# A change to a kernel

A Trainium2 kernel in raw Bass for eight cores. Each change is traced through the code before it is run; then its result is given, and at the end why.

## The reference

~~~python
import jax, jax.numpy as jnp
from jax import lax
import numpy as np
D_MODEL = 1024
BATCH = 32
SEQ = 2048
DEPTH = 2
N_Q_HEADS = 8
N_KV_HEADS = 2
HEAD_DIM = 64
WINDOW = 128
ATTN_BLOCK = 128
ATTN_WIDTH = N_Q_HEADS * HEAD_DIM
KV_WIDTH = N_KV_HEADS * HEAD_DIM
CONV_WIDTH = D_MODEL - ATTN_WIDTH
CONV_KERNEL = 31
IN0_WIDTH = ATTN_WIDTH + 2 * KV_WIDTH + 2 * CONV_WIDTH
POOL_WINDOWS = (2, 4, 8, 16)
POOL_WIDTH = D_MODEL // 2
POOL_GROUP = POOL_WIDTH // len(POOL_WINDOWS)
SGU_WIDTH = D_MODEL - POOL_WIDTH
SGU_HEADS = 4
SGU_HEAD_DIM = SGU_WIDTH // SGU_HEADS
SGU_CHUNK = 128
IN1_WIDTH = POOL_WIDTH + 2 * SGU_WIDTH
D_FF = -(-(8 * D_MODEL) // (3 * 256)) * 256
N_EVEN = (DEPTH + 1) // 2
N_ODD = DEPTH // 2
EPS = 1e-5
kernel_name = "hybrid_swa_conformer_pool_sgu"
def rms_norm(x, g):
    xf = x.astype(jnp.float32)
    y = xf * lax.rsqrt(jnp.mean(xf * xf, axis=-1, keepdims=True) + EPS)
    return (y * g.astype(jnp.float32)).astype(x.dtype)
def layer_norm(x, g, b):
    xf = x.astype(jnp.float32)
    mu = jnp.mean(xf, axis=-1, keepdims=True)
    var = jnp.mean(jnp.square(xf - mu), axis=-1, keepdims=True)
    y = (xf - mu) * lax.rsqrt(var + EPS)
    return (y * g.astype(jnp.float32) + b.astype(jnp.float32)).astype(x.dtype)
def sliding_window_attention(q, k, v, sinks):
    B, S = q.shape[0], q.shape[1]
    nb = S // ATTN_BLOCK
    G = N_Q_HEADS // N_KV_HEADS
    qb = q.reshape(B, nb, ATTN_BLOCK, N_KV_HEADS, G, HEAD_DIM)
    kb = k.reshape(B, nb, ATTN_BLOCK, N_KV_HEADS, HEAD_DIM)
    vb = v.reshape(B, nb, ATTN_BLOCK, N_KV_HEADS, HEAD_DIM)
    def with_prev(t):
        prev = jnp.pad(t, ((0, 0), (1, 0), (0, 0), (0, 0), (0, 0)))[:, :-1]
        return jnp.concatenate([prev, t], axis=2)
    kw, vw = with_prev(kb), with_prev(vb)
    logits = jnp.einsum('bnqkgd,bnskd->bnkgqs', qb, kw).astype(jnp.float32) * (HEAD_DIM ** -0.5)
    qi = jnp.arange(ATTN_BLOCK)[:, None]
    r = jnp.arange(2 * ATTN_BLOCK)[None, :]
    dist = qi + ATTN_BLOCK - r
    band = (dist >= 0) & (dist < WINDOW)
    key_pos = jnp.arange(nb)[:, None, None] * ATTN_BLOCK + r[None] - ATTN_BLOCK
    mask = band[None] & (key_pos >= 0)
    logits = jnp.where(mask[None, :, None, None], logits, -jnp.inf)
    sink = sinks.astype(jnp.float32).reshape(1, 1, N_KV_HEADS, G, 1, 1)
    m = jnp.maximum(jnp.max(logits, axis=-1, keepdims=True), sink)
    p = jnp.exp(logits - m)
    probs = p / (jnp.sum(p, axis=-1, keepdims=True) + jnp.exp(sink - m))
    out = jnp.einsum('bnkgqs,bnskd->bnqkgd', probs.astype(v.dtype), vw)
    return out.reshape(B, S, ATTN_WIDTH)
def conformer_conv(c, conv_w, conv_b, ln_g, ln_b):
    a, gate = jnp.split(c, 2, axis=-1)
    h = a * jax.nn.sigmoid(gate)
    h = lax.conv_general_dilated(
        h, conv_w[:, None, :].astype(h.dtype), window_strides=(1,),
        padding=[(CONV_KERNEL - 1, 0)],
        dimension_numbers=('NWC', 'WIO', 'NWC'),
        feature_group_count=CONV_WIDTH) + conv_b
    h = layer_norm(h, ln_g, ln_b)
    return jax.nn.silu(h)
def multiscale_pool(z, w_pool, scale):
    S = z.shape[1]
    zf = z.astype(jnp.float32)
    cs = jnp.cumsum(zf, axis=1)
    t = jnp.arange(S)
    outs = []
    for g, w in enumerate(POOL_WINDOWS):
        lo, hi = g * POOL_GROUP, (g + 1) * POOL_GROUP
        c = cs[..., lo:hi]
        prev = jnp.pad(c, ((0, 0), (w, 0), (0, 0)))[:, :S]
        cnt = jnp.minimum(t + 1, w).astype(jnp.float32)[:, None]
        pooled = (c - prev) / cnt - zf[..., lo:hi]
        outs.append(jnp.einsum('bsc,cd->bsd', pooled.astype(z.dtype), w_pool[g]))
    return jnp.concatenate(outs, axis=-1) * scale
def chunked_spatial_gating(z, ln_g, ln_b, w_s, b_s):
    B, S = z.shape[0], z.shape[1]
    u, v = jnp.split(jax.nn.gelu(z), 2, axis=-1)
    v = layer_norm(v, ln_g, ln_b)
    nc = S // SGU_CHUNK
    vc = v.reshape(B, nc, SGU_CHUNK, SGU_HEADS, SGU_HEAD_DIM)
    causal = jnp.tril(jnp.ones((SGU_CHUNK, SGU_CHUNK), dtype=bool))
    w = jnp.where(causal[None], w_s, jnp.zeros_like(w_s))
    mixed = jnp.einsum('gts,bcsgh->bctgh', w, vc) + b_s.T[None, None, :, :, None]
    return u * mixed.reshape(B, S, SGU_WIDTH)
def swiglu(h, w_gate, w_up, w_down):
    return (jax.nn.silu(h @ w_gate) * (h @ w_up)) @ w_down
def setup_inputs(seed: int = 0) -> dict:
    key = jax.random.key(seed)
    ks = jax.random.split(key, 24)
    f32 = jnp.float32
    def nrm(k, shape, s):
        return jax.random.normal(k, shape, f32) * s
    def gain(k, shape):
        return 1.0 + 0.02 * jax.random.normal(k, shape, f32)
    return {
        'x': jax.random.normal(ks[0], (BATCH, SEQ, D_MODEL), f32),
        'mix_norm': gain(ks[1], (DEPTH, D_MODEL)),
        'a_w_in': nrm(ks[2], (N_EVEN, D_MODEL, IN0_WIDTH), D_MODEL ** -0.5),
        'a_b_in': nrm(ks[3], (N_EVEN, IN0_WIDTH), 0.02),
        'a_sinks': nrm(ks[4], (N_EVEN, N_Q_HEADS), 1.0),
        'a_conv_w': nrm(ks[5], (N_EVEN, CONV_KERNEL, CONV_WIDTH), CONV_KERNEL ** -0.5),
        'a_conv_b': nrm(ks[6], (N_EVEN, CONV_WIDTH), 0.02),
        'a_cln_g': gain(ks[7], (N_EVEN, CONV_WIDTH)),
        'a_cln_b': nrm(ks[8], (N_EVEN, CONV_WIDTH), 0.02),
        'a_w_out': nrm(ks[9], (N_EVEN, D_MODEL, D_MODEL), D_MODEL ** -0.5),
        'c_w_in': nrm(ks[10], (N_ODD, D_MODEL, IN1_WIDTH), D_MODEL ** -0.5),
        'c_w_pool': nrm(ks[11], (N_ODD, len(POOL_WINDOWS), POOL_GROUP, POOL_GROUP), POOL_GROUP ** -0.5),
        'c_pool_scale': gain(ks[12], (N_ODD, POOL_WIDTH)),
        'c_sln_g': gain(ks[13], (N_ODD, SGU_WIDTH)),
        'c_sln_b': nrm(ks[14], (N_ODD, SGU_WIDTH), 0.02),
        'c_w_s': nrm(ks[15], (N_ODD, SGU_HEADS, SGU_CHUNK, SGU_CHUNK), SGU_CHUNK ** -0.5),
        'c_b_s': gain(ks[16], (N_ODD, SGU_HEADS, SGU_CHUNK)),
        'c_w_out': nrm(ks[17], (N_ODD, D_MODEL, D_MODEL), D_MODEL ** -0.5),
        'ffn_norm': gain(ks[18], (DEPTH, D_MODEL)),
        'ffn_w_gate': nrm(ks[19], (DEPTH, D_MODEL, D_FF), D_MODEL ** -0.5),
        'ffn_w_up': nrm(ks[20], (DEPTH, D_MODEL, D_FF), D_MODEL ** -0.5),
        'ffn_w_down': nrm(ks[21], (DEPTH, D_FF, D_MODEL), D_FF ** -0.5),
        'final_norm': gain(ks[22], (D_MODEL,)),
    }
def reference(x, mix_norm, a_w_in, a_b_in, a_sinks, a_conv_w, a_conv_b, a_cln_g, a_cln_b, a_w_out,
              c_w_in, c_w_pool, c_pool_scale, c_sln_g, c_sln_b, c_w_s, c_b_s, c_w_out,
              ffn_norm, ffn_w_gate, ffn_w_up, ffn_w_down, final_norm):
    B, S = x.shape[0], x.shape[1]
    h = x
    for i in range(DEPTH):
        j = i // 2
        hn = rms_norm(h, mix_norm[i])
        if i % 2 == 0:
            z = hn @ a_w_in[j] + a_b_in[j]
            q = z[..., :ATTN_WIDTH].reshape(B, S, N_Q_HEADS, HEAD_DIM)
            k = z[..., ATTN_WIDTH:ATTN_WIDTH + KV_WIDTH].reshape(B, S, N_KV_HEADS, HEAD_DIM)
            v = z[..., ATTN_WIDTH + KV_WIDTH:ATTN_WIDTH + 2 * KV_WIDTH].reshape(B, S, N_KV_HEADS, HEAD_DIM)
            c = z[..., ATTN_WIDTH + 2 * KV_WIDTH:]
            attn = sliding_window_attention(q, k, v, a_sinks[j])
            conv = conformer_conv(c, a_conv_w[j], a_conv_b[j], a_cln_g[j], a_cln_b[j])
            h = h + jnp.concatenate([attn, conv], axis=-1) @ a_w_out[j]
        else:
            z = hn @ c_w_in[j]
            pool = multiscale_pool(z[..., :POOL_WIDTH], c_w_pool[j], c_pool_scale[j])
            sgu = chunked_spatial_gating(z[..., POOL_WIDTH:], c_sln_g[j], c_sln_b[j], c_w_s[j], c_b_s[j])
            h = h + jnp.concatenate([pool, sgu], axis=-1) @ c_w_out[j]
        h = h + swiglu(rms_norm(h, ffn_norm[i]), ffn_w_gate[i], ffn_w_up[i], ffn_w_down[i])
    return rms_norm(h, final_norm)
~~~

## The kernel

This version passes the check below. Parts that the changes do not touch are left out, as marked.

~~~python
import numpy as np
import concourse.bass as bass
import concourse.mybir as mybir
from concourse.bass_utils import run_bass_kernel_spmd
F32 = mybir.dt.float32
BF = mybir.dt.bfloat16
AF = mybir.ActivationFunctionType
ALU = mybir.AluOpType
AX = mybir.AxisListType
NCORES = 8
D = 1024
KD = 8
NF = 22
ST = 512
NB = 4
EPS = 1e-5
SLAB = 4096
RF = 5
RM = 2
NDIAG = 32
LOOK = 6
PE_MARGIN = 0.8
NDSEM = 8
C_GMIX0, C_GMIX1, C_GFFN0, C_GFFN1 = 0, 8, 16, 24
C_BIN = 32
C_CONVW = 46
C_CONVB = 170
C_CLNG = 174
C_CLNB = 178
C_PSCALE = 182
C_SINK = 186
C_SLNG = 194
NCOL = 198
K_IDENT = 0
K_MASK = 128
K_TRIL = 640
K_POOL = 768
NCST = 768 + 1536
B_SLNB, B_BV, B_GFIN = 0, 512, 640
NBC = 1664
def _esize(dt):
    return 2 if dt == BF else 4
class Op:
    __slots__ = ("id", "stream", "emit", "deps", "sig", "cnt", "dma", "dsem", "dval", "tag", "cost", "lat", "succ",
                 "nrem", "ready", "fin", "table", "prio")
class Prog:
    STREAMS = ("pe", "act", "dve", "pool", "sp")
    def __init__(self):
        self.nc = bass.Bass("TRN2", target_bir_lowering=False)
        self.ops = []
        self.streams = {s: [] for s in self.STREAMS}
        self.track = {}
        self.ndma = {s: 0 for s in self.STREAMS}
        self.dma_ops = {s: [] for s in self.STREAMS}
        self.out_dmas = []
        self.tag = "M"
        self.ranks = (0.0, 0.0)
        self.frozen = set()
        self.pebuf = []
    @staticmethod
    def _rng(ap):
        t = ap.tensor
        es = _esize(ap.dtype)
        dims = ap.ap
        space = str(ap.space)
        if "DRAM" in space.upper() or "HBM" in space.upper():
            lo = ap.offset
            ext = 0
            for (stp, cnt) in dims:
                ext += (cnt - 1) * abs(stp)
            return (t.name, lo * es, (lo + ext + 1) * es, 0, 128, 0, 0, 0)
        pstep, pcnt = dims[0]
        p0 = ap.start_partition()
# ... lines 74 to 77 left out
        if "PSUM" in space.upper():
            b0 = (lo * es) // 2048
            b1 = ((lo + ext + 1) * es + 2047) // 2048
            return ("~psum", b0 * 2048, b1 * 2048, 0, 128, 0, 0, 0)
        S = a = L = 0
        free = [(abs(stp), cnt) for (stp, cnt) in dims[1:] if cnt > 1 and stp != 0]
        if len(free) > 1:
            big = max(stp for stp, cnt in free)
            inner = sum((cnt - 1) * stp for stp, cnt in free if stp < big) + 1
            if inner < big and (lo % big) + inner <= big:
                S, a, L = big * es, (lo % big) * es, inner * es
        return (t.name, lo * es, (lo + ext + 1) * es, p0, p0 + pcnt, S, a, L)
    @staticmethod
    def _hit(r, lo, hi, p0, p1, S, a, L):
        if not (r[0] < hi and lo < r[1] and r[2] < p1 and p0 < r[3]):
            return False
        rS, ra, rL = r[7]
        if S and rS:
# ... lines 96 to 98 left out
        if S or rS:
            if S:
                s_, x0, xl, c0, c1 = S, a, L, r[0], r[1]
            else:
                s_, x0, xl, c0, c1 = rS, ra, rL, lo, hi
            m = c0 % s_
            n = c1 - c0
            if m + n <= s_:
                return x0 < m + n and m < x0 + xl
        return True
    @staticmethod
    def _covers(lo, hi, p0, p1, S, a, L, r):
        if not (lo <= r[0] and r[1] <= hi and p0 <= r[2] and r[3] <= p1):
            return False
        if not S:
            return True
        rS, ra, rL = r[7]
        if rS == S:
            return a <= ra and ra + rL <= a + L
        m = r[0] % S
        return a <= m and m + (r[1] - r[0]) <= a + L
    def pe(self, item, reads, write, cost):
        self.pebuf.append((item, reads, write, cost))
# ... lines 122 to 134 left out
        def emit(e, buf=buf):
            first = None
            ins = None
            for it, rd, w, c in buf:
                ins = it(e)
            return ins
        self.add("pe", emit, rr=reads, ww=writes, cost=sum(c for _, _, _, c in buf))
    def add(self, stream, emit, reads=(), writes=(), dma=False, is_out=False, cost=0.1, lat=0.0, table=None, rr=None,
            ww=None):
        if stream != "pe":
            self.flush()
        op = Op()
        op.id = len(self.ops)
        op.stream = stream
        op.emit = emit
        op.deps = set()
        op.sig = False
        op.cnt = 0
        op.dma = dma
        op.dsem = None
        op.dval = 0
        op.tag = self.tag
        op.prio = self.ranks[0] if stream == "pe" else self.ranks[1]
        op.cost = cost
        op.lat = lat
        op.table = table
        if dma:
            n = self.ndma[stream]
            self.ndma[stream] = n + 1
            op.dsem = n % NDSEM
            op.dval = 16 * (n // NDSEM + 1)
            if n >= NDSEM:
                op.deps.add(self.dma_ops[stream][n - NDSEM].id)
            self.dma_ops[stream].append(op)
            if is_out:
                self.out_dmas.append(op)
        if rr is None:
            rr = [self._rng(a) for a in reads if a is not None]
            ww = [self._rng(a) for a in writes if a is not None]
        for (name, lo, hi, p0, p1, S, a, L) in rr:
            excl = name == "~psum"
            for rec in self.track.get(name, ()):
                if (rec[5] or (excl and rec[6][0] != stream)) and self._hit(rec, lo, hi, p0, p1, S, a, L):
                    op.deps.add(rec[4])
        for (name, lo, hi, p0, p1, S, a, L) in ww:
            assert name not in self.frozen or stream == "pool", name
            for rec in self.track.get(name, ()):
                if self._hit(rec, lo, hi, p0, p1, S, a, L):
                    op.deps.add(rec[4])
        op.deps.discard(op.id)
        ekey = (stream, dma and op.id)
        for (name, lo, hi, p0, p1, S, a, L) in ww:
            lst = self.track.setdefault(name, [])
            lst[:] = [r for r in lst if not self._covers(lo, hi, p0, p1, S, a, L, r)]
            lst.append((lo, hi, p0, p1, op.id, True, ekey, (S, a, L)))
        for (name, lo, hi, p0, p1, S, a, L) in rr:
            if name in self.frozen:
                continue
            lst = self.track.setdefault(name, [])
            lst.append((lo, hi, p0, p1, op.id, False, ekey, (S, a, L)))
        self.ops.append(op)
        return op
    SEM = 0.12
    def schedule(self):
        ops = self.ops
        for op in ops:
            op.succ = []
            op.nrem = len(op.deps)
            op.ready = 0.0
            op.fin = None
        for op in ops:
            for d in op.deps:
                ops[d].succ.append(op)
        free = {s: 0.0 for s in self.STREAMS}
        cand = {s: [] for s in self.STREAMS}
        order = {s: [] for s in self.STREAMS}
        table = [None]
        dfree = [0.0]
        for op in ops:
            if op.nrem == 0:
                cand[op.stream].append(op)
        left = len(ops)
        while left:
            best = None
            bt = 0.0
            for s in self.STREAMS:
                c = cand[s]
                if not c:
                    continue
                t = min(o.ready for o in c)
                if t < free[s]:
                    t = free[s]
                if best is None or t < bt:
                    best, bt = s, t
            c = cand[best]
            pick = None
            for o in c:
                if o.ready <= bt and (pick is None or (o.prio, o.id) < (pick.prio, pick.id)):
                    pick = o
            c.remove(pick)
            dur = pick.cost
            if pick.table is not None and pick.table != "any":
                if table[0] is None or table[0] not in pick.table:
                    dur += 1.28
                    table[0] = pick.table[0]
                elif len(pick.table) == 1:
                    table[0] = pick.table[0]
            if pick.dma:
                st = max(dfree[0], bt)
                dfree[0] = st + dur
                pick.fin = st + dur + pick.lat
                free[best] = bt + 0.1
            else:
                free[best] = bt + dur
                pick.fin = bt + dur + pick.lat
            order[best].append(pick)
            left -= 1
            for o in pick.succ:
                if o.stream == best and not pick.dma:
                    r = pick.fin if best != "pe" else bt + dur
                else:
                    r = pick.fin + self.SEM + (PE_MARGIN if o.stream == "pe" else 0.0)
                if r > o.ready:
                    o.ready = r
                o.nrem -= 1
                if o.nrem == 0:
                    cand[o.stream].append(o)
        self.streams = order
        return max(free.values())
    def emit_all(self, block, sems, dsems):
        self.flush()
        self.model_end = self.schedule()
        ops = self.ops
        for op in ops:
            for d in op.deps:
                dop = ops[d]
                if not dop.dma:
                    if dop.stream == "pe" and op.stream == "pe" and not op.dma:
                        continue
                    dop.sig = True
        for s in self.STREAMS:
            c = 0
            for op in self.streams[s]:
                if (not op.dma) and op.sig:
                    c += 1
                    op.cnt = c
        nwaits = {s: 0 for s in self.STREAMS}
        def run_stream(s, eng):
            seen = {}
            for op in self.streams[s]:
                waits = {}
                for d in op.deps:
                    dop = ops[d]
                    if dop.dma:
                        key = ("d", dop.stream, dop.dsem)
                        val = dop.dval
                    else:
                        if dop.stream == "pe" and s == "pe" and not op.dma:
                            continue
                        key = ("c", dop.stream)
                        val = dop.cnt
                    if waits.get(key, 0) < val:
                        waits[key] = val
                for key, val in waits.items():
                    if seen.get(key, 0) >= val:
                        continue
                    seen[key] = val
                    sem = dsems[key[1]][key[2]] if key[0] == "d" else sems[key[1]]
                    eng.wait_ge(sem, val)
                    nwaits[s] += 1
                ins = op.emit(eng)
                if op.dma:
                    ins.then_inc(dsems[s][op.dsem], 16)
                elif op.sig:
                    ins.then_inc(sems[s], 1)
            if s == "sp":
                fin = {}
                for op in self.out_dmas:
                    key = (op.stream, op.dsem)
                    fin[key] = max(fin.get(key, 0), op.dval)
                for (st_, di), val in fin.items():
                    eng.wait_ge(dsems[st_][di], val)
        @block.tensor
        def _(e):
            run_stream("pe", e)
        @block.scalar
        def _(e):
            run_stream("act", e)
        @block.vector
        def _(e):
            run_stream("dve", e)
        @block.gpsimd
        def _(e):
            run_stream("pool", e)
        @block.sync
        def _(e):
            run_stream("sp", e)
        self.nwaits = nwaits
def perm_q():
    idx = np.zeros(512, dtype=np.int64)
    for c in range(4):
        for half in range(2):
            for d in range(64):
                idx[c * 128 + half * 64 + d] = (half * 4 + c) * 64 + d
    return idx
def perm_in0():
    pq = perm_q()
    cols = list(pq) + list(range(512, 768))
    for cc in range(4):
        cols += list(range(768 + cc * 128, 768 + (cc + 1) * 128))
        cols += list(range(1280 + cc * 128, 1280 + (cc + 1) * 128))
    return np.array(cols, dtype=np.int64)
def host_consts():
# ... lines 348 to 353 left out
    NEG = -30000.0
# ... lines 355 to 362 left out
        prev = np.where((t + 128 - s) < w, 1.0 / w, 0.0)
# ... lines 364 to 369 left out
def slab_list():
    out = [("in0", j) for j in range(4)] + [("out0", j) for j in range(2)]
    out += [("gu0", j) for j in range(11)] + [("dn0", j) for j in range(6)]
    out += [("in1", j) for j in range(3)] + [("out1", j) for j in range(2)]
    out += [("gu1", j) for j in range(11)] + [("dn1", j) for j in range(6)]
    return out
DNF = ((0, 8), (8, 16), (16, 22))
def slab_width(key):
    nm, j = key
    if nm == "in0" and j == 3:
        return 8 * 256
    if nm.startswith("dn"):
        lo, hi = DNF[j % 3]
        return (hi - lo) * 512
    return SLAB
def pack_slabs(a_w_in, a_w_out, c_w_in, c_w_out, wg, wu, wd):
    keys = slab_list()
    wsrc = np.zeros((len(keys), 128, SLAB), dtype=np.float32)
    rows = lambda w: w.reshape(-1, 128, w.shape[1]).transpose(1, 0, 2)
    for i, (nm, j) in enumerate(keys):
# ... lines 390 to 402 left out
        else:
            l = int(nm[2])
            half, part = divmod(j, 3)
            lo, hi = DNF[part]
            blk = rows(wd[l][lo * 128:hi * 128, half * 512:(half + 1) * 512])
        n = slab_width((nm, j))
        wsrc[i, :, :n] = blk.reshape(128, n)
# ... lines 410 to 452 left out
def build(nseq, seqlen, dbg=None):
    pg = Prog()
    nc = pg.nc
    nst_seq = seqlen // ST
    ntiles = nseq * nst_seq
    keys = slab_list()
    kidx = {k: i for i, k in enumerate(keys)}
    dram_in = lambda name, shape: nc.dram_tensor(name, shape, F32, kind="ExternalInput").ap()
    x = dram_in("x", [nseq, seqlen, D])
    wsrc = dram_in("wsrc", [len(keys), 128, SLAB])
    cols_d = dram_in("cols", [128, NCOL])
    rows_d = dram_in("rows", [1, 512])
# ... lines 465 to 468 left out
    out = nc.dram_tensor("out", [nseq, seqlen, D], F32, kind="ExternalOutput").ap()
    wscr = nc.dram_tensor("wscr", [len(keys), 128, SLAB], BF).ap()
    import contextlib
    es = contextlib.ExitStack()
    with es:
        sb = lambda name, shape, dt: es.enter_context(nc.sbuf_tensor(name, shape, dt))
# ... lines 475 to 480 left out
        bvb = sb("bvb", [128, 128], F32)
        gfin = sb("gfin", [128, 1024], F32)
        sgb = sb("sgb", [128, 4, 128], F32)
        poolm = sb("poolm", [128, 12, 128], BF)
        wpool_b = sb("wpool_b", [128, 4, 128], BF)
        wst_b = sb("wst_b", [128, 4, 128], BF)
        col_eps = sb("col_eps", [128, 1], F32)
        col_mh = sb("col_mh", [128, 1], F32)
        stat = sb("stat", [128, 6, 16], F32)
        small = sb("small", [128, 2, 32], F32)
        vsm = sb("vsm", [128, 4, 16], F32)
        diagbuf = sb("diagbuf", [128, NDIAG, 128], BF)
        ringF = sb("ringF", [128, RF, SLAB], BF)
        ringM = sb("ringM", [128, RM, SLAB], BF)
        h = [sb("h%d" % i, [128, NB, D], F32) for i in range(3)]
        hnT_F = sb("hnTF", [128, NB, KD, 128], BF)
        hnT_M = sb("hnTM", [128, NB, KD, 128], BF)
        hnrow = [sb("hnr%d" % i, [128, D], BF) for i in range(2)]
        sqj = sb("sqj", [128, 512], BF)
        actb = sb("actb", [128, NF, ST], BF)
        th = [sb("th%d" % i, [128, ST], F32) for i in range(2)]
        kT = sb("kT", [128, 128 + ST], BF)
        vtok = sb("vtok", [128, 1 + NB, 128], BF)
        glu = sb("glu", [128, 4, 30 + ST], BF)
        zprev = sb("zprev", [128, 512], BF)
        catA = sb("catA", [128, NB, 4, 128], BF)
        catB = sb("catB", [128, 4, ST], BF)
        arena = sb("arena", [128, 8 * 1024], BF)
        psum = es.enter_context(nc.psum_tensor("psum", [128, 8, 512], F32))
        sems = {s: es.enter_context(nc.semaphore("sem_" + s)) for s in Prog.STREAMS}
        dsems = {s: [es.enter_context(nc.semaphore("dsem_%s%d" % (s, i))) for i in range(NDSEM)]
                 for s in ("sp", "pool", "act")}
        block = es.enter_context(nc.Block())
        KB = 1024
        def view(t, off_b, nelem, dt):
            o = off_b // 2
            n = nelem * _esize(dt) // 2
            v = t[:, o:o + n]
            return v if dt == BF else v.bitcast(dt)
        hm_flat = hnT_M[:].rearrange("p b k t -> p (b k t)")
        ab_flat = actb[:].rearrange("p f t -> p (f t)")
        Sm = view(arena, 0, 1024, F32).rearrange("p (g s) -> p g s", s=256)
        gl_th = view(arena, 0, 512, F32)
        gl_a = view(arena, 2 * KB, 512, F32)
        Pn = view(arena, 4 * KB, 1024, BF).rearrange("p (g s) -> p g s", s=256)
        PT = view(arena, 6 * KB, 1024, BF).rearrange("p (a c) -> p a c", c=512)
        cv = view(arena, 8 * KB, 2048, F32).rearrange("p (c t) -> p c t", t=ST)
        cvb = view(hm_flat, 0, 2048, BF).rearrange("p (c t) -> p c t", t=ST)
        cvq = view(hm_flat, 4 * KB, 2048, BF).rearrange("p (c t) -> p c t", t=ST)
        rst = view(hm_flat, 0, 512, F32)
        ztok = view(arena, 0, 2048, BF).rearrange("p (b c) -> p b c", c=512)
        vg = [view(arena, 4 * KB + i * 2 * KB, 512, F32) for i in range(2)]
        vln = view(arena, 8 * KB, 2048, BF).rearrange("p (b c) -> p b c", c=512)
        sgt = [view(arena, 12 * KB + i * 2 * KB, 512, F32) for i in range(2)]
        uT = catB
        cstg = view(ab_flat, 0, 1536, F32)
        wsf = view(ab_flat, 8 * KB, 512, F32).rearrange("p (g t) -> p g t", t=128)
        wpf = view(ab_flat, 10 * KB, 512, F32).rearrange("p (g t) -> p g t", t=128)
        slnb = view(ab_flat, 12 * KB, 512, F32)
        rowf = view(ab_flat, 14 * KB, 512, F32)[0:1, :]
        onef = view(ab_flat, 16 * KB, 128, F32)[0:1, :]
        trilf = view(ab_flat, 17 * KB, 128, F32)
        FROZEN = ("cols_s", "nsink", "hbg", "identb", "mask2", "onesm_b", "bvb", "gfin", "sgb", "poolm", "wpool_b",
                  "wst_b", "col_eps", "col_mh", "wscr")
        def fsz(ap):
            n = 1
            for stp, c in ap.ap[1:]:
                n *= c
            return n
        def insb(ap):
            return "PSUM" not in str(ap.space).upper()
        def mm(o, lhsT, rhs, start, stop):
            n = fsz(o)
            c = max(n, 64) / 2400.0 + 0.003
            if lhsT.dtype == F32:
                c *= 4
            pg.pe(lambda e: e.matmul(o, lhsT=lhsT, rhs=rhs, start=start, stop=stop), [lhsT, rhs], o, c)
        def tr(o, in_, idn):
            pg.pe(lambda e: e.transpose(o, in_, idn), [in_, idn], o, 0.057)
        TABS = {"Tanh": ("exp", "silu", "gelu"), "Exp": ("exp",), "Silu": ("silu",), "Gelu_apprx_tanh": ("gelu",),
                "Sqrt": ("sqrt",)}
        def act(o, in_, func, bias=None, scale=None, accum=None):
            kw = {}
            rd = [in_]
            if bias is not None:
                kw["bias"] = bias
                if not isinstance(bias, float):
                    rd.append(bias)
            if scale is not None:
                kw["scale"] = scale
                if not isinstance(scale, float):
                    rd.append(scale)
            wr = [o]
            c = 0.17 + fsz(o) * 0.00083
            if accum is not None:
                kw["accum_out"] = accum
                wr.append(accum)
                c += 0.1
            tab = TABS.get(str(func).split(".")[-1], "any")
            pg.add("act", lambda e: e.activation(out=o, in_=in_, func=func, **kw), reads=rd, writes=wr, cost=c,
                   table=tab)
        def vcost(o, ins, fast):
            n = fsz(o)
            k = 0.00104
            if fast and insb(o) and all(insb(a) for a in ins):
                k *= 0.5
            return 0.15 + n * k
        def tt(o, a, b, op, eng="dve"):
            c = vcost(o, [a, b], o.dtype == BF and a.dtype == BF and b.dtype == BF)
            if eng == "pool":
                c = 0.15 + fsz(o) * 0.0022
            pg.add(eng, lambda e: e.tensor_tensor(out=o, in0=a, in1=b, op=op), reads=[a, b], writes=[o], cost=c)
        def ts(o, a, s1, op0, s2=None, op1=None, eng="dve"):
# ... lines 594 to 598 left out
            c = vcost(o, [a], True)
            if eng == "pool":
                c = 0.08 + fsz(o) * 0.0023
            if op1 is None:
# ... lines 603 to 607 left out
        def stt(o, a, s, b, op0, op1):
            rd = [a, b]
            if not isinstance(s, float):
                rd.append(s)
            pg.add("dve", lambda e: e.scalar_tensor_tensor(out=o, in0=a, scalar=s, in1=b, op0=op0, op1=op1),
                   reads=rd, writes=[o], cost=vcost(o, [a, b], False))
        def cp(o, a, eng="dve"):
            if eng == "act":
                pg.add("act", lambda e: e.activation(out=o, in_=a, func=AF.Copy), reads=[a], writes=[o],
                       cost=0.17 + fsz(o) * 0.00083, table="any")
            else:
                c = vcost(o, [a], True) if eng == "dve" else 0.15 + fsz(o) * 0.0015
                pg.add(eng, lambda e: e.tensor_copy(out=o, in_=a), reads=[a], writes=[o], cost=c)
        def memset(o, val, eng="dve"):
            pg.add(eng, lambda e: e.memset(o, val), reads=[], writes=[o], cost=0.1 + fsz(o) * 0.0005)
        def recip(o, a):
            pg.add("dve", lambda e: e.reciprocal(out=o, in_=a), reads=[a], writes=[o], cost=0.15 + fsz(o) * 0.0064)
        def reduce_max(o, a):
            pg.add("dve", lambda e: e.tensor_reduce(out=o, in_=a, axis=AX.X, op=ALU.max), reads=[a], writes=[o],
                   cost=0.15 + fsz(a) * 0.00104)
        def dma(o, in_, q="sp", rd_track=True, is_out=False, kind="ld"):
            reads = [in_] if rd_track else []
            n = 4 if o.dtype == F32 else 2
            for stp, c in o.ap:
                n *= c
            rate = 0.114e6 if kind == "cast" else 0.29e6
            pg.add(q, lambda e: e.dma_start(out=o, in_=in_), reads=reads, writes=[o], dma=True, is_out=is_out,
                   cost=n / rate, lat=2.5)
        def col(c):
            return cols[:, c:c + 1]
        bank = lambda b: psum[:, b, :]
        bankb = lambda b: psum[:, b, :].bitcast(BF)
        BF_ = (0, 1, 2)
        BM_ = (3, 4, 5, 6, 7)
        rr = {"f": 0, "m": 0}
        def fbank():
            rr["f"] += 1
            return BF_[rr["f"] % len(BF_)]
        def mbank():
            rr["m"] += 1
            return BM_[rr["m"] % len(BM_)]
        conv_state = {"n": 0}
        def conv_to(n):
            while conv_state["n"] < min(n, len(keys)):
                i = conv_state["n"]
                conv_state["n"] = i + 1
                w = slab_width(keys[i])
                dma(wscr[i, :, 0:w], wsrc[i, :, 0:w], q="pool", rd_track=False, kind="cast")
        class Ring:
            def __init__(self, buf, slots):
                self.buf = buf
                self.slots = slots
                self.seq = []
                self.loaded = 0
                self.used = 0
                self.freed = 0
            def fill(self):
                while self.loaded < min(self.freed + self.slots, len(self.seq)):
                    q = self.loaded
                    self.loaded = q + 1
                    key = self.seq[q]
                    i = kidx[key]
                    conv_to(i + 1 + LOOK)
                    w = slab_width(key)
                    dma(self.buf[:, q % self.slots, 0:w], wscr[i, :, 0:w], q="sp")
            def take(self, key):
                q = self.used
                assert self.seq[q] == key, (self.seq[q], key)
                assert q < self.loaded
                self.used = q + 1
                return self.buf[:, q % self.slots, :]
            def free(self):
                self.freed += 1
                self.fill()
        rF = Ring(ringF, RF)
        rM = Ring(ringM, RM)
        dma(cols[:], cols_d, rd_track=False)
        dma(cstg[:, 0:768], cst_d[:, 0:768], rd_track=False)
        for t_ in range(min(3, ntiles)):
            s_, st_ = divmod(t_, nst_seq)
            if t_ == 0:
                dma(h[0][:], x[s_, st_ * ST:(st_ + 1) * ST, :].rearrange("(b p) d -> p b d", p=128), rd_track=False)
        dma(wsf, wst_d, rd_track=False)
        dma(wpf, wpool_d, rd_track=False)
        dma(slnb, bc_d[:, B_SLNB:B_SLNB + 512], rd_track=False)
        dma(bvb[:], bc_d[:, B_BV:B_BV + 128], rd_track=False)
        dma(gfin[:], bc_d[:, B_GFIN:B_GFIN + 1024], rd_track=False)
        dma(rowf, rows_d, rd_track=False)
        conv_to(LOOK)
        cp(identb[:], cstg[:, K_IDENT:K_IDENT + 128])
        cp(mask2[:], cstg[:, K_MASK:K_MASK + 512].rearrange("p (a s) -> p a s", s=256))
        cp(trilf, cstg[:, K_TRIL:K_TRIL + 128])
        dma(cstg[:], cst_d[:, K_POOL:K_POOL + 1536], rd_track=False)
        memset(onesm_b[:], 1.0 / 512.0)
        memset(onef, 1.0)
        memset(col_eps[:], EPS)
        memset(col_mh[:], -0.5)
        memset(kT[:, 0:128], 0.0)
        memset(vtok[:, 0, :], 0.0)
        memset(zprev[:], 0.0)
        ts(nsink[:], cols[:, C_SINK:C_SINK + 8], -1.0, ALU.mult)
        for cc in range(4):
            ts(hbg[:, cc:cc + 1], col(C_BIN + 7 + 2 * cc), 0.5, ALU.mult)
        for g in range(4):
            tt(wsf[:, g, :], wsf[:, g, :], trilf, ALU.mult)
        cp(wst_b[:], wsf)
        cp(wpool_b[:], wpf)
        cp(poolm[:], cstg[:].rearrange("p (m t) -> p m t", t=128))
        bk0 = mbank()
        for g in range(4):
            o_ = psum[:, bk0, g * 128:(g + 1) * 128]
            mm(o_, slnb[:, g * 128:(g + 1) * 128], wsf[:, g, :], True, False)
            mm(o_, onef, rowf[:, g * 128:(g + 1) * 128], False, True)
        cp(sgb[:], bank(bk0).rearrange("p (g t) -> p g t", t=128))
        pg.flush()
        pg.frozen = set(FROZEN)
        def load_x(ti):
            if ti >= ntiles:
                return
            s_, st_ = divmod(ti, nst_seq)
            dma(h[ti % 3][:], x[s_, st_ * ST:(st_ + 1) * ST, :].rearrange("(b p) d -> p b d", p=128), rd_track=False)
        S_A, S_F0, S_C, S_F1, S_FIN, S_C2 = range(6)
        def ss(stg, half, b):
            return stat[:, stg, half * 4 + b:half * 4 + b + 1]
        def rstd(stg, b):
            return stat[:, stg, 8 + b:9 + b]
        def pow_rstd(stg, b):
            pg.add("pool", lambda e, o=rstd(stg, b): e.tensor_tensor(out=o, in0=o, in1=col_mh[:], op=ALU.pow),
                   reads=[rstd(stg, b), col_mh[:]], writes=[rstd(stg, b)], cost=0.5)
        def resid(hh, b, half, src_bank, stg, half_scale):
            hs = hh[:, b, half * 512:(half + 1) * 512]
            if half_scale:
                stt(hs, bank(src_bank), 0.5, hs, ALU.mult, ALU.add)
            else:
                tt(hs, bank(src_bank), hs, ALU.add)
            act(sqj[:], hs, AF.Square, scale=1.0 / 32.0, accum=ss(stg, half, b))
            if half == 1:
                stt(rstd(stg, b), ss(stg, 1, b), EPS, ss(stg, 0, b), ALU.add, ALU.add)
                pow_rstd(stg, b)
        def n_scale(hh, stg, b):
            act(hnrow[b % 2][:], hh[:, b, :], AF.Copy, scale=rstd(stg, b))
        def n_tr(stg, b, gcol, dst):
            bk = mbank()
            pv = bankb(bk).rearrange("p (k t) -> p k t", t=128)
            for k in range(KD):
                tr(pv[:, k, :], hnrow[b % 2][:, k * 128:(k + 1) * 128], identb[:])
            g_ = cols[:, gcol:gcol + 8].unsqueeze(2).broadcast_to([128, 8, 128])
            tt(dst[:, b, :, :], pv, g_, ALU.mult)
        MM = 216
        def norm_items(hh, stg, gcol, dst):
            it = []
            it.append((lambda: (n_scale(hh, stg, 0), n_scale(hh, stg, 1)), 0, 2500))
            it.append((lambda: n_tr(stg, 0, gcol, dst), 2 * MM, 500))
            it.append((lambda: (n_scale(hh, stg, 2), n_tr(stg, 1, gcol, dst)), 2 * MM, 500))
            it.append((lambda: (n_scale(hh, stg, 3), n_tr(stg, 2, gcol, dst)), 2 * MM, 2000))
            it.append((lambda: n_tr(stg, 3, gcol, dst), 2 * MM, 2500))
            return it
        def out_items(hh, lhs, nm, stg, gcol, dst):
            it = []
            box = {}
            def grp(half, b):
                if b == 0:
                    box["w"] = rM.take((nm, half)).rearrange("p (k c) -> p k c", c=512)
                w = box["w"]
                bk = mbank()
                for k in range(KD):
                    mm(bank(bk), lhs(k, b), w[:, k, :], k == 0, k == KD - 1)
                resid(hh, b, half, bk, stg, False)
                if b == NB - 1:
                    rM.free()
            for half in range(2):
                for b in range(NB):
                    it.append((lambda half=half, b=b: grp(half, b), 8 * MM, 1500))
                    if half == 1 and b == 2:
                        it.append((lambda: n_scale(hh, stg, 0), 0, 0))
                    if half == 1 and b == 3:
                        it.append((lambda: n_scale(hh, stg, 1), 0, 500))
                        it.append((lambda: n_tr(stg, 0, gcol, dst), 2 * MM, 500))
            it.append((lambda: (n_scale(hh, stg, 2), n_tr(stg, 1, gcol, dst)), 2 * MM, 1500))
            it.append((lambda: (n_scale(hh, stg, 3), n_tr(stg, 2, gcol, dst)), 2 * MM, 2500))
            it.append((lambda: n_tr(stg, 3, gcol, dst), 2 * MM, 1500))
            return it
        dstate = {"i": 0}
        def gen_diag(cc):
            slots = []
            for j in range(31):
                dslot = dstate["i"] % NDIAG
                dstate["i"] += 1
                ts(diagbuf[:, dslot, :], identb[:], col(C_CONVW + cc * 31 + j), ALU.mult, 0.5, ALU.mult, eng="pool")
                slots.append(dslot)
            return slots
        def A_items(ti):
            s_, st_ = divmod(ti, nst_seq)
            first = st_ == 0
            hh = h[ti % 3]
            hT = hnT_M
            it = []
            def stats(b):
                act(hnrow[b % 2][:], hh[:, b, :], AF.Square, scale=1.0 / 32.0, accum=ss(S_A, 0, b))
                ts(rstd(S_A, b), ss(S_A, 0, b), EPS, ALU.add)
                pow_rstd(S_A, b)
            def start():
                if first:
                    memset(glu[:, :, 0:30], 0.0)
                else:
                    cp(kT[:, 0:128], kT[:, ST:ST + 128], eng="pool")
                    cp(vtok[:, 0, :], vtok[:, NB, :], eng="pool")
                    cp(glu[:, :, 0:30], glu[:, :, ST:ST + 30], eng="pool")
                for b in range(NB):
                    stats(b)
            it.append((start, 0, 4000))
            it += norm_items(hh, S_A, C_GMIX0, hT)
            box = {}
            def take(j):
                wid = 512 if j < 3 else 256
                box["w"] = rM.take(("in0", j))[:, 0:8 * wid].rearrange("p (k c) -> p k c", c=wid)
            def chan(bk, c0):
                w = box["w"]
                for k in range(KD):
                    mm(bank(bk).rearrange("p (b t) -> p b t", t=128), w[:, k, c0:c0 + 128], hT[:, :, k, :],
                       k == 0, k == KD - 1)
            def q_(c):
                if c == 0:
                    take(0)
                bk = mbank()
                chan(bk, c * 128)
                act(catA[:, :, c, :], bank(bk).rearrange("p (b t) -> p b t", t=128), AF.Identity, bias=col(C_BIN + c))
                if c == 3:
                    rM.free()
                    take(1)
            def k_():
                bk = mbank()
                chan(bk, 0)
                act(kT[:, 128:128 + ST], bank(bk), AF.Identity, bias=col(C_BIN + 4))
            def v_():
                bk = mbank()
                w = box["w"]
                for b in range(NB):
                    for k in range(KD):
                        mm(psum[:, bk, b * 128:(b + 1) * 128], hT[:, b, k, :], w[:, k, 128:256], k == 0, k == KD - 1)
                tt(vtok[:, 1:1 + NB, :], bank(bk).rearrange("p (b c) -> p b c", c=128),
                   bvb[:].unsqueeze(1).broadcast_to([128, NB, 128]), ALU.add)
            def ga(cc):
                bk = mbank()
                chan(bk, {0: 256, 1: 0, 2: 256, 3: 0}[cc])
                act(gl_a, bank(bk), AF.Identity, bias=col(C_BIN + 6 + 2 * cc))
            def gg(cc):
                bk = mbank()
                chan(bk, {0: 384, 1: 128, 2: 384, 3: 128}[cc])
                act(gl_th, bank(bk), AF.Tanh, bias=hbg[:, cc:cc + 1], scale=0.5)
                stt(glu[:, cc, 30:30 + ST], gl_th, 1.0, gl_a, ALU.add, ALU.mult)
                if cc in (0, 2):
                    rM.free()
                    take(2 if cc == 0 else 3)
                if cc == 3:
                    rM.free()
# ... lines 864 to 871 left out
            B_T, B_O, B_CV = 5, 6, 7
            dsl = {}
            def conv(cc, part):
                if part == 0:
                    dsl[cc] = gen_diag(cc)
                for j in (range(0, 16) if part == 0 else range(16, 31)):
                    mm(bank(B_CV), diagbuf[:, dsl[cc][j], :], glu[:, cc, j:j + ST], j == 0, j == 30)
                if part == 1:
                    act(cv[:, cc, :], bank(B_CV), AF.Identity, bias=col(C_CONVB + cc))
                    act(cvb[:, cc, :], bank(B_CV), AF.Identity, bias=col(C_CONVB + cc))
                    act(cvq[:, cc, :], bank(B_CV), AF.Square, bias=col(C_CONVB + cc))
            def ln1():
                for cc in range(4):
                    mm(bank(B_CV), onesm_b[:], cvb[:, cc, :], cc == 0, cc == 3)
                for cc in range(4):
                    mm(bank(B_T), onesm_b[:], cvq[:, cc, :], cc == 0, cc == 3)
                act(rst, bank(B_CV), AF.Square)
                tt(rst, bank(B_T), rst, ALU.subtract)
                act(rst, rst, AF.Sqrt, bias=col_eps[:], scale=1.0)
                recip(rst, rst)
            def ln2(cc):
                tt(cv[:, cc, :], cv[:, cc, :], bank(B_CV), ALU.subtract)
                stt(cv[:, cc, :], cv[:, cc, :], col(C_CLNG + cc), rst, ALU.mult, ALU.mult)
                act(catB[:, cc, :], cv[:, cc, :], AF.Silu, bias=col(C_CLNB + cc))
# ... lines 896 to 907 left out
            def att_E(p):
                so = small[:, p % 2, :]
                for g in range(4):
                    act(Sm[:, g, :], Sm[:, g, :], AF.Exp, bias=so[:, 4 + g:5 + g], scale=0.125,
                        accum=so[:, 16 + g:17 + g])
                act(so[:, 12:16], so[:, 8:12], AF.Exp)
                tt(so[:, 16:20], so[:, 16:20], so[:, 12:16], ALU.add)
                recip(so[:, 20:24], so[:, 16:20])
                for g in range(4):
                    ts(Pn[:, g, :], Sm[:, g, :], so[:, 20 + g:21 + g], ALU.mult)
            def att_T(p):
                PTp = bankb(B_T).rearrange("p (a g q) -> p a g q", g=4, q=128)
                for a in range(2):
                    for g in range(4):
                        tr(PTp[:, a, g, :], Pn[:, g, a * 128:(a + 1) * 128], identb[:])
                cp(PT[:], bankb(B_T).rearrange("p (a c) -> p a c", c=512), eng="act")
            def att_PV(p):
                b, kv = divmod(p, 2)
                ph = kv * 64
                for a in range(2):
                    mm(psum[ph:ph + 64, B_O, :], vtok[:, b + a, ph:ph + 64], PT[:, a, :], a == 0, a == 1)
                if kv == 1:
                    cp(catA[:, b, :, :], bank(B_O).rearrange("p (g q) -> p g q", q=128), eng="act")
# ... lines 931 to 936 left out
            NP = 2 * NB
# ... lines 938 to 952 left out
            return it
        def C_items(ti):
            s_, st_ = divmod(ti, nst_seq)
            first = st_ == 0
# ... lines 957 to 960 left out
            def take(j):
                box["w"] = rM.take(("in1", j)).rearrange("p (k c) -> p k c", c=512)
            def tok(bk, b):
                for k in range(KD):
                    mm(bank(bk), hT[:, b, k, :], box["w"][:, k, :], k == 0, k == KD - 1)
            def z_(b):
                if b == 0:
                    take(0)
                bk = mbank()
                tok(bk, b)
                cp(ztok[:, b, :], bank(bk), eng=("act" if b % 2 else "dve"))
                if b == NB - 1:
                    rM.free()
                    take(1)
# ... lines 975 to 990 left out
            def vn_(b):
                ts(vln[:, b, :], vg[b % 2], vsm[:, b, 6:7], ALU.subtract, vsm[:, b, 8:9], ALU.mult)
            def u_(c):
                bk = mbank()
                for k in range(KD):
                    mm(bank(bk).rearrange("p (b t) -> p b t", t=128), box["w"][:, k, c * 128:(c + 1) * 128],
                       hT[:, :, k, :], k == 0, k == KD - 1)
                act(uT[:, c, :], bank(bk), AF.Gelu_apprx_tanh)
                if c == 3:
                    rM.free()
# ... lines 1001 to 1014 left out
            def pw_(g):
                bk = mbank()
                v4 = bank(bk).rearrange("p (b t) -> p b t", t=128)
                mm(v4, wpool_b[:, g, :], catA[:, :, g, :], True, True)
                act(catA[:, :, g, :], v4, AF.Copy, scale=col(C_PSCALE + g))
            def sg_(g):
                bk = mbank()
                for b in range(NB):
                    mm(psum[:, bk, b * 128:(b + 1) * 128], vln[:, b, g * 128:(g + 1) * 128], wst_b[:, g, :], True, True)
                t4 = sgt[g % 2].rearrange("p (b t) -> p b t", t=128)
                stt(t4, bank(bk).rearrange("p (b t) -> p b t", t=128), col(C_SLNG + g),
                    sgb[:, g:g + 1, :].broadcast_to([128, NB, 128]), ALU.mult, ALU.add)
                tt(catB[:, g, :], sgt[g % 2], uT[:, g, :], ALU.mult)
# ... lines 1028 to 1045 left out
            return it
        def F_items(ti, l):
            hh = h[ti % 3]
            hT = hnT_F
# ... lines 1050 to 1052 left out
            def g_(f):
                if f % 2 == 0:
                    box["w"] = rF.take(("gu%d" % l, f // 2)).rearrange("p (k c) -> p k c", c=512)
                bk = fbank()
                box["bg"] = bk
                c0 = (f % 2) * 128
                for k in range(KD):
                    mm(bank(bk).rearrange("p (b t) -> p b t", t=128), box["w"][:, k, c0:c0 + 128], hT[:, :, k, :],
                       k == 0, k == KD - 1)
                act(th[f % 2][:], bank(bk), AF.Tanh, scale=0.5)
            def u_(f):
# ... lines 1064 to 1071 left out
                tt(actb[:, f, :], bank(bk), th[f % 2][:], ALU.mult)
            def d_(half, b, part):
                if b == 0 and part == 0:
                    box["d"] = [rF.take(("dn%d" % l, half * 3 + j)).rearrange("p (f c) -> p f c", c=512) for j in range(3)]
# ... lines 1076 to 1092 left out
            return it
        def fin_items(ti):
            hh = h[ti % 3]
            s_, st_ = divmod(ti, nst_seq)
            def fin(b):
                stt(hh[:, b, :], hh[:, b, :], rstd(S_FIN, b), gfin[:], ALU.mult, ALU.mult)
                t0 = st_ * ST + b * 128
                dma(out[s_, t0:t0 + 128, :], hh[:, b, :], q="sp", is_out=True)
            return [(lambda b=b: fin(b)) for b in range(NB)]
        for t_ in range(1, ntiles):
# ... lines 1103 to 1107 left out
        for t_ in range(1, ntiles):
# ... lines 1109 to 1121 left out
        def run(items, tag, ranks):
            pg.tag = tag
            pg.ranks = ranks
            for itm in items:
                fn = itm[0] if isinstance(itm, tuple) else itm
                fn()
                pg.flush()
# ... lines 1129 to 1143 left out
_CACHE = {}
def kernel(**inputs):
    xs = np.asarray(inputs["x"])
    B, S, _ = xs.shape
# ... lines 1148 to 1157 left out
~~~

## The check

Each version is built for the chip and then run in the instruction-level simulator with its race detector on. The run must end, and the outputs must be finite and agree with the reference within bounds. A version can fail by a data race, a semaphore race, a deadlock, NaN or inf, wrong values, a read of memory that it has not written, or a refusal by the build. The simulator fills memory that was never written with NaN and refuses most reads of bytes that still belong to an earlier tile.

## Change 1, to the kernel above

~~~diff
--- before.py
+++ after.py
@@ -17,10 +17,10 @@
 SLAB = 4096
 RF = 5
 RM = 2
-NDIAG = 32
-LOOK = 6
+NDIAG = 28
+LOOK = 0
 PE_MARGIN = 0.8
-NDSEM = 8
+NDS = {"sp": 12, "act": 4, "pool": 32}
 C_GMIX0, C_GMIX1, C_GFFN0, C_GFFN1 = 0, 8, 16, 24
 C_BIN = 32
 C_CONVW = 46
@@ -159,13 +159,6 @@
         op.lat = lat
         op.table = table
         if dma:
-            n = self.ndma[stream]
-            self.ndma[stream] = n + 1
-            op.dsem = n % NDSEM
-            op.dval = 16 * (n // NDSEM + 1)
-            if n >= NDSEM:
-                op.deps.add(self.dma_ops[stream][n - NDSEM].id)
-            self.dma_ops[stream].append(op)
             if is_out:
                 self.out_dmas.append(op)
         if rr is None:
@@ -209,7 +202,7 @@
         cand = {s: [] for s in self.STREAMS}
         order = {s: [] for s in self.STREAMS}
         table = [None]
-        dfree = [0.0]
+        dfree = {s: 0.0 for s in self.STREAMS}
         for op in ops:
             if op.nrem == 0:
                 cand[op.stream].append(op)
@@ -240,8 +233,16 @@
                 elif len(pick.table) == 1:
                     table[0] = pick.table[0]
             if pick.dma:
-                st = max(dfree[0], bt)
-                dfree[0] = st + dur
+                prev = self.dma_ops[best]
+                n = len(prev)
+                pick.dsem = n % NDS[best]
+                pick.dval = 16 * (n // NDS[best] + 1)
+                if n >= NDS[best]:
+                    pick.deps.add(prev[n - NDS[best]].id)
+                    bt = max(bt, prev[n - NDS[best]].fin)
+                prev.append(pick)
+                st = max(dfree[best], bt)
+                dfree[best] = st + dur
                 pick.fin = st + dur + pick.lat
                 free[best] = bt + 0.1
             else:
@@ -496,7 +497,7 @@
         hnT_F = sb("hnTF", [128, NB, KD, 128], BF)
         hnT_M = sb("hnTM", [128, NB, KD, 128], BF)
         hnrow = [sb("hnr%d" % i, [128, D], BF) for i in range(2)]
-        sqj = sb("sqj", [128, 512], BF)
+        sqj = {c: sb("sqj" + c, [128, 512], BF) for c in "FM"}
         actb = sb("actb", [128, NF, ST], BF)
         th = [sb("th%d" % i, [128, ST], F32) for i in range(2)]
         kT = sb("kT", [128, 128 + ST], BF)
@@ -508,7 +509,7 @@
         arena = sb("arena", [128, 8 * 1024], BF)
         psum = es.enter_context(nc.psum_tensor("psum", [128, 8, 512], F32))
         sems = {s: es.enter_context(nc.semaphore("sem_" + s)) for s in Prog.STREAMS}
-        dsems = {s: [es.enter_context(nc.semaphore("dsem_%s%d" % (s, i))) for i in range(NDSEM)]
+        dsems = {s: [es.enter_context(nc.semaphore("dsem_%s%d" % (s, i))) for i in range(NDS[s])]
                  for s in ("sp", "pool", "act")}
         block = es.enter_context(nc.Block())
         KB = 1024
@@ -630,7 +631,7 @@
             n = 4 if o.dtype == F32 else 2
             for stp, c in o.ap:
                 n *= c
-            rate = 0.114e6 if kind == "cast" else 0.29e6
+            rate = 0.085e6 if kind == "cast" else 0.29e6
             pg.add(q, lambda e: e.dma_start(out=o, in_=in_), reads=reads, writes=[o], dma=True, is_out=is_out,
                    cost=n / rate, lat=2.5)
         def col(c):
@@ -683,17 +684,15 @@
         rM = Ring(ringM, RM)
         dma(cols[:], cols_d, rd_track=False)
         dma(cstg[:, 0:768], cst_d[:, 0:768], rd_track=False)
-        for t_ in range(min(3, ntiles)):
-            s_, st_ = divmod(t_, nst_seq)
-            if t_ == 0:
-                dma(h[0][:], x[s_, st_ * ST:(st_ + 1) * ST, :].rearrange("(b p) d -> p b d", p=128), rd_track=False)
+        for b_ in range(NB):
+            dma(h[0][:, b_, :], x[0, b_ * 128:(b_ + 1) * 128, :], rd_track=False)
         dma(wsf, wst_d, rd_track=False)
         dma(wpf, wpool_d, rd_track=False)
         dma(slnb, bc_d[:, B_SLNB:B_SLNB + 512], rd_track=False)
         dma(bvb[:], bc_d[:, B_BV:B_BV + 128], rd_track=False)
         dma(gfin[:], bc_d[:, B_GFIN:B_GFIN + 1024], rd_track=False)
         dma(rowf, rows_d, rd_track=False)
-        conv_to(LOOK)
+        conv_to(len(keys))
         cp(identb[:], cstg[:, K_IDENT:K_IDENT + 128])
         cp(mask2[:], cstg[:, K_MASK:K_MASK + 512].rearrange("p (a s) -> p a s", s=256))
         cp(trilf, cstg[:, K_TRIL:K_TRIL + 128])
@@ -725,7 +724,9 @@
             if ti >= ntiles:
                 return
             s_, st_ = divmod(ti, nst_seq)
-            dma(h[ti % 3][:], x[s_, st_ * ST:(st_ + 1) * ST, :].rearrange("(b p) d -> p b d", p=128), rd_track=False)
+            for b in range(NB):
+                t0 = st_ * ST + b * 128
+                dma(h[ti % 3][:, b, :], x[s_, t0:t0 + 128, :], rd_track=False)
         S_A, S_F0, S_C, S_F1, S_FIN, S_C2 = range(6)
         def ss(stg, half, b):
             return stat[:, stg, half * 4 + b:half * 4 + b + 1]
@@ -740,7 +741,7 @@
                 stt(hs, bank(src_bank), 0.5, hs, ALU.mult, ALU.add)
             else:
                 tt(hs, bank(src_bank), hs, ALU.add)
-            act(sqj[:], hs, AF.Square, scale=1.0 / 32.0, accum=ss(stg, half, b))
+            act(sqj["F" if half_scale else "M"][:], hs, AF.Square, scale=1.0 / 32.0, accum=ss(stg, half, b))
             if half == 1:
                 stt(rstd(stg, b), ss(stg, 1, b), EPS, ss(stg, 0, b), ALU.add, ALU.add)
                 pow_rstd(stg, b)
~~~

### Trace

1. The diff, hunk by hunk.
 - Constants: `NDIAG` 32 to 28, `LOOK` 6 to 0, `NDSEM` 8 replaced by `NDS = {"sp": 12, "act": 4, "pool": 32}`.
 - `add`: the DMA semaphore index, its value and the reuse dependency are removed.
 - `schedule`: `dfree` becomes one value per stream; the index, value and reuse dependency are set when a DMA is picked.
 - SBUF: `sqj` becomes two buffers, `sqjF` and `sqjM`.
 - `dsems`: sized by `NDS[s]`.
 - `dma`: the modelled cast rate changes.
 - First load of `h[0]`: four DMAs, one per block `b_`.
 - `conv_to(len(keys))` replaces `conv_to(LOOK)`.
 - `load_x`: four DMAs per tile.
 - `resid`: the scratch is chosen by `half_scale`.

2. `NDIAG = 28`, space. `diagbuf` is `[128, NDIAG, 128]` in bf16, so four slots fewer frees 4 x 128 x 2 = 1024 bytes per partition. The second `sqj` adds 512 x 2 = 1024 bytes. The net growth is 0 bytes, so space is not at issue.

3. `NDIAG = 28`, indices. The reader of the slots is `conv`, and the writer is `gen_diag(cc)`:
 `for j in range(31): dslot = dstate["i"] % NDIAG; dstate["i"] += 1; ts(diagbuf[:, dslot, :], identb[:], col(C_CONVW + cc * 31 + j), ...)`.
 Question: does one call still get 31 distinct slots? First call, `cc` = 0, `i` from 0 to 30: j = 0..27 take slots 0..27, then j = 28, 29, 30 take slots 0, 1, 2. Slots 0, 1 and 2 are therefore each written twice inside one call. With 32 slots a call had 31 distinct ones.

4. Whether a matmul reads slot 0 between the two writes. `conv(cc, 0)` runs `dsl[cc] = gen_diag(cc)` in full, and only then the loop `for j in (range(0, 16) if part == 0 else range(16, 31))` with `mm(bank(B_CV), diagbuf[:, dsl[cc][j], :], glu[:, cc, j:j + ST], j == 0, j == 30)`. All 31 `ts` calls are recorded before the first matmul. In `add`, the second write to slot 0 hits the record of the first (`if self._hit(rec, ...)`: `op.deps.add(rec[4])`) and then replaces it through `_covers`. The matmul for j = 0 then depends on the write for j = 28. The order is fixed by dependencies, so the detector sees no race, and the contents are fixed too: slot 0 holds the diagonal for tap 28.

5. Effect on later channels. `cc` = 1 starts at `i` = 31: j = 0..24 take slots 3..27, and j = 25..30 take slots 0..5. Slots 3, 4 and 5 belong to j = 0, 1, 2 and are overwritten by j = 28, 29, 30. For any start s, j and j + 28 share `(s + j) % 28`, so taps 0, 1 and 2 are lost in every `cc` of every tile, including the last. The weights of taps 28, 29 and 30 multiply `glu[:, cc, 0:ST]`, `1:` and `2:` in place of their own.

6. Size of the error. Three of 31 terms per output carry an independent weight of the same scale, so the relative error of the convolution is near sqrt(2 x 3 / 31), about 0.44. At the first tile of a sequence the halo `glu[:, :, 0:30]` is zero, which spares only the positions whose three oldest taps fall in it, about 30 of 512. The result passes through `ln1`, `ln2` and Silu into `catB`, half of the input of the output product. Everything stays finite: the values are ordinary weights and `rst` keeps `col_eps`. This is a numeric fault far above rounding.

7. Remaining places: semaphores set in `schedule`. Question: can two DMAs in flight share one semaphore? For pool, n = 32 gets `dsem` 0 and `dval` 32 and adds a dependency on `prev[0]`, which has value 16. `run_stream` turns that into `eng.wait_ge(sem, 16)` on the issuing stream, since `dop.dma` gives key `("d", stream, dsem)`. The Trainium skill's DMA page asks for one semaphore per in-flight slot, and this wait supplies that. `dval` follows the order of the picks, which is the emission order (`order[best].append(pick)`), so `seen` is not fooled. `emit_all` calls `schedule` before it reads `dsem`, and the `fin` loop reads `dval` afterwards.

8. Deadlock through the added dependency. The target was picked earlier in the same global loop, so every wait points backward in pick order, and each stream is emitted in that order. No cycle can close. Semaphores: 12 + 4 + 32 + 5 = 53, under the 256 on the core, of which some are reserved.

9. All casts up front. `slab_list` gives 4 + 2 + 11 + 6 + 3 + 2 + 11 + 6 = 45 keys, so casts 32..44 reuse semaphores 0..12. They are recorded before `pg.frozen = set(FROZEN)`, and a ring load still finds the write record of `wscr[i]`, since the read loop in `add` scans `track` for frozen names too. `conv_to` in `fill` then does nothing. Casting remains on `q="pool"`, as the skill requires. Up to 32 casts in flight, against 8, press on the software descriptor ring; the Trainium skill warns of overflow there, but the number of descriptors that fits is not stated, so this stays a minor doubt.

10. Block loads of `h`. `h[ti % 3][:, b, :]` for b = 0..3 covers bytes b x 4096 to (b + 1) x 4096 per partition, which together is the whole tile. Each is tracked separately, so a reader of block b waits for its own DMA and the load waits for earlier readers of that block. The first load uses `x[0, b_ * 128:(b_ + 1) * 128, :]`, the same rows as before.

11. `sqj` split. Each buffer is written by `act` and its contents are not read in the printed lines; only `accum` is used. `dfree` and the cast rate alter modelled times only.

12. Weighing. The semaphore change, the up-front casts and the split loads close on printed lines. The slot wrap in `gen_diag` does not: it is certain on every schedule, ordered by dependencies, finite, and large. The forecast is that the run ends with outputs that disagree with the reference.

Verdict before the run: it gives wrong values (chance of passing: 3 in 100).

### Result

The version gave wrong values.

~~~text
output 0 (32, 2048, 1024): relative error 2.148e-01 (under 2e-2 is asked for); farthest at (16, 1385, 338): 1.4974431991577148 for 0.1205851286649704
~~~

## Trying a fix

Steps 3 to 5 found it: with `NDIAG = 28`, taps 0, 1 and 2 lose their slots. The finite relative error 2.148e-01, against 2e-2, fits; (16, 1385, 338) lies past the zero halo. Generating each part's 16 or 15 diagonals separately keeps 28 slots and the space total.

~~~diff
--- before.py
+++ after.py
@@ -790,7 +790,7 @@
             return it
         dstate = {"i": 0}
-        def gen_diag(cc):
+        def gen_diag(cc, js):
             slots = []
-            for j in range(31):
+            for j in js:
                 dslot = dstate["i"] % NDIAG
                 dstate["i"] += 1
@@ -874,8 +874,8 @@
             dsl = {}
             def conv(cc, part):
-                if part == 0:
-                    dsl[cc] = gen_diag(cc)
-                for j in (range(0, 16) if part == 0 else range(16, 31)):
-                    mm(bank(B_CV), diagbuf[:, dsl[cc][j], :], glu[:, cc, j:j + ST], j == 0, j == 30)
+                js = range(0, 16) if part == 0 else range(16, 31)
+                dsl[cc] = gen_diag(cc, js)
+                for j in js:
+                    mm(bank(B_CV), diagbuf[:, dsl[cc][j - js[0]], :], glu[:, cc, j:j + ST], j == 0, j == 30)
                 if part == 1:
                     act(cv[:, cc, :], bank(B_CV), AF.Identity, bias=col(C_CONVB + cc))
~~~

At most 16 slots are written before their matmuls are recorded, so no live tap is overwritten among 28. A later batch that reuses a slot depends on the recorded matmul that read it. All such dependencies point backward, so no cycle forms, and SBUF does not grow. The remaining doubts are a left-out caller of `gen_diag` and a second fault that the wrong values hid, for example in the up-front casts. Both look unlikely. Chance of passing: 91 in 100.

The patched version passed the check.

The pass confirms that the batches of 16 and 15 diagonals cure the fault within 28 slots and that the build accepts the new `gen_diag` signature; the patched version was not run on a chip. The two `sqj` buffers, the split loads and the up-front casts stay as changed. The patch gives up only recording all 31 diagonals ahead of part 0's matmuls. No hunk was tested alone, and the printed lines show no other place to mend.

## Why change 1 failed

The rule is from the code: a ring that is filled before it is read needs at least as many slots as one fill writes. `add` orders an overwrite after the first write and a later read after the overwrite, but it cannot bring the lost entry back. Before the change, 31 consecutive values modulo 32 were distinct, which protected one `gen_diag(cc)` call. A chip executing the failing program would apply the same wrong weights (not run).

The trace in hindsight. Steps 3 to 5 decided it, and they hold: the wrap for `cc` = 0 (slots 0, 1, 2) and `cc` = 1 (slots 3, 4, 5), and the order of all `ts` calls before the matmuls. Step 11 is wrong in its "only": `schedule` picks by the modelled times, so `dfree` and the cast rate can also change the order in which the streams are emitted. The tracked dependencies hold in either order. Recounted: 1024 bytes freed and 1024 added, 53 semaphores, 45 slabs, casts 32..44 on semaphores 0..12, block offsets of 4096 bytes.

The failing run ended and was reported for its values. The patched version passes with the semaphore change, the up-front casts and the split loads left in place, so no second fault showed in the check. The doubt of step 9, up to 32 casts in flight on the software descriptor ring, remains open for a chip, on which the version was not run. The deciding steps rest on printed lines, except the `pg.add` call inside `ts`, the first part of `flush` and the lines of `_rng` that set `lo` and `ext` for SBUF, on which step 4 relies and which are left out. The callers of `conv`, on which the "every `cc` of every tile" of step 5 relies, are left out too.

To carry over. When a change shrinks a rotating buffer, compare its slot count with the number of entries recorded from the write of one entry up to its last read, that entry included; dependency tracking orders an overwrite inside one fill but does not preserve the lost entry.
